# Per-head q/k mean-square sums moved to split float32r matmuls, with the scratch buffers around them re-homed

A Trainium2 kernel in raw Bass, reviewed for correctness before it was run.

## The reference

~~~python
import math
import jax, jax.numpy as jnp
from jax import lax
import numpy as np
D_MODEL = 1024
BATCH = 1
SEQ = 512
DEPTH = 2
DEC_BATCH = 8
DEC_SEQ = 1
PAST_LEN = 1024
PAGE_SIZE = 128
N_MIXERS = 2
N_CONV_LAYERS = (DEPTH + 1) // 2
N_ATTN_LAYERS = DEPTH // 2
SC_WIDTH = 3
GROUPS = ((128, 1), (512, 4), (2048, 16))
N_GROUPS = len(GROUPS)
H_SLOT = 8
HEAD_DIM = 64
ATTN_WIDTH = H_SLOT * HEAD_DIM
QKV_WIDTH = N_GROUPS * 3 * ATTN_WIDTH
N_BUCKETS = 32
MAX_DISTANCE = 2048
QB = 128
D_FF = 2816
FFN_CONV_WIDTH = 3
EPS = 1e-6
SCALE = HEAD_DIM ** -0.5
NEG = -1e30
kernel_name = 'hybrid_shortconv_dilated_swa_convffn_step'
def rmsnorm(x, g):
    xf = x.astype(jnp.float32)
    r = lax.rsqrt(jnp.mean(xf * xf, axis=-1, keepdims=True) + EPS)
    return (xf * r).astype(x.dtype) * g
def causal_dwconv(u, hist, w):
    width = w.shape[0]
    t = u.shape[1]
    uh = jnp.concatenate([hist.astype(u.dtype), u], axis=1)
    out = w[0] * uh[:, 0:t]
    for j in range(1, width):
        out = out + w[j] * uh[:, j:j + t]
    return out, uh[:, uh.shape[1] - (width - 1):]
def shortconv_mixer(h, hist, w_in, conv_w, w_out):
    bg, cg, xv = jnp.split(h @ w_in, 3, axis=-1)
    conv, new_hist = causal_dwconv(cg * xv, hist, conv_w)
    return (bg * conv) @ w_out, new_hist
def convffn(h, hist, w_gate, w_up, conv_w, conv_b, w_down):
    gconv, new_hist = causal_dwconv(h @ w_gate, hist, conv_w)
    return (jax.nn.silu(gconv + conv_b) * (h @ w_up)) @ w_down, new_hist
def project_qkv(h, w_qkv, q_norm, k_norm):
    b, t, _ = h.shape
    p = (h @ w_qkv).reshape(b, t, N_GROUPS, 3, H_SLOT, HEAD_DIM)
    q = rmsnorm(p[:, :, :, 0], q_norm)
    k = rmsnorm(p[:, :, :, 1], k_norm)
    v = p[:, :, :, 2]
    return q, k, v
def _t5_bucket(dist):
    exact = N_BUCKETS // 2
    n = np.asarray(dist, dtype=np.float32)
    large = exact + np.log(np.maximum(n, 1.0) / exact) / math.log(MAX_DISTANCE / exact) * (N_BUCKETS - exact)
    large = np.minimum(np.floor(large), N_BUCKETS - 1)
    return np.where(n < exact, n, large).astype(np.int32)
def _group_biases(rel_bias):
    out = []
    for g, (win, dil) in enumerate(GROUPS):
        bucket = _t5_bucket(dil * np.arange(win // dil + 1))
        out.append(jnp.take(rel_bias, bucket, axis=0)[:, g * H_SLOT:(g + 1) * H_SLOT].T)
    return out
def dilated_branch(q, span_k, span_v, idx, valid, bias):
    idx_c = np.maximum(idx, 0).astype(np.int32)
    kg = jnp.take(span_k, idx_c, axis=1)
    vg = jnp.take(span_v, idx_c, axis=1)
    logits = jnp.einsum('bqhd,bqkhd->bqhk', q, kg, preferred_element_type=jnp.float32) * SCALE
    logits = logits + bias.astype(jnp.float32)[None, None]
    logits = jnp.where(valid[None, :, None, :], logits, NEG)
    m = jnp.max(logits, axis=-1, keepdims=True)
    e = jnp.exp(logits - m)
    s = jnp.sum(e, axis=-1, keepdims=True)
    out = jnp.einsum('bqhk,bqkhd->bqhd', (e / s).astype(span_v.dtype), vg)
    lse = (m + jnp.log(s))[..., 0]
    return out, lse
def merge_groups(outs, lses):
    w = jax.nn.softmax(jnp.stack(lses, axis=0), axis=0)
    out = w[0][..., None].astype(outs[0].dtype) * outs[0]
    for g in range(1, len(outs)):
        out = out + w[g][..., None].astype(outs[g].dtype) * outs[g]
    return out
def dilated_attention_prompt(q, k, v, biases):
    b, t = q.shape[0], q.shape[1]
    pads = []
    for g, (win, dil) in enumerate(GROUPS):
        pw = ((0, 0), (win, 0), (0, 0), (0, 0))
        pads.append((jnp.pad(k[:, :, g], pw), jnp.pad(v[:, :, g], pw)))
    qi = np.arange(QB, dtype=np.int32)[:, None]
    def block(t0):
        qb = lax.dynamic_slice_in_dim(q, t0, QB, axis=1)
        outs, lses = [], []
        for g, (win, dil) in enumerate(GROUPS):
            back = dil * np.arange(win // dil + 1, dtype=np.int32)[None, :]
            span_k = lax.dynamic_slice_in_dim(pads[g][0], t0, win + QB, axis=1)
            span_v = lax.dynamic_slice_in_dim(pads[g][1], t0, win + QB, axis=1)
            valid = (t0 + jnp.asarray(qi - back, dtype=jnp.int32)) >= 0
            o, l = dilated_branch(qb[:, :, g], span_k, span_v, qi + win - back, valid, biases[g])
            outs.append(o)
            lses.append(l)
        return merge_groups(outs, lses)
    out = lax.map(block, jnp.arange(t // QB, dtype=jnp.int32) * QB)
    out = jnp.moveaxis(out, 0, 1).reshape(b, t, ATTN_WIDTH)
    new_cache = []
    for g, (win, dil) in enumerate(GROUPS):
        keep = min(win, t)
        new_cache.append(jnp.stack([k[:, t - keep:, g], v[:, t - keep:, g]], axis=2))
    return out, new_cache
def dilated_attention_sample(q, k, v, caches, biases):
    b, s = q.shape[0], q.shape[1]
    qi = np.arange(s, dtype=np.int32)[:, None]
    outs, lses, new_cache = [], [], []
    for g, (win, dil) in enumerate(GROUPS):
        cache = caches[g]
        keep = cache.shape[1]
        back = dil * np.arange(win // dil + 1, dtype=np.int32)[None, :]
        span_k = jnp.concatenate([cache[:, :, 0], k[:, :, g]], axis=1)
        span_v = jnp.concatenate([cache[:, :, 1], v[:, :, g]], axis=1)
        idx = keep + qi - back
        o, l = dilated_branch(q[:, :, g], span_k, span_v, idx, jnp.asarray(idx >= 0), biases[g])
        outs.append(o)
        lses.append(l)
        n = span_k.shape[1]
        new_cache.append(jnp.stack([span_k[:, n - keep:], span_v[:, n - keep:]], axis=2))
    return merge_groups(outs, lses).reshape(b, s, ATTN_WIDTH), new_cache
def setup_inputs(seed: int = 0) -> dict:
    key = jax.random.key(seed)
    ks = jax.random.split(key, 24)
    def nrm(k, shape, scale):
        return scale * jax.random.normal(k, shape, jnp.float32)
    buf = [min(win, PAST_LEN) for win, _ in GROUPS]
    return {
        'x_prompt': nrm(ks[0], (BATCH, SEQ, D_MODEL), 1.0),
        'x_sample': nrm(ks[1], (DEC_BATCH, DEC_SEQ, D_MODEL), 1.0),
        'state_sc_conv': nrm(ks[2], (N_CONV_LAYERS, DEC_BATCH, SC_WIDTH - 1, D_MODEL), 1.0),
        'cache_kv_d1': nrm(ks[3], (N_ATTN_LAYERS, DEC_BATCH, buf[0], 2, H_SLOT, HEAD_DIM), 1.0),
        'cache_kv_d4': nrm(ks[4], (N_ATTN_LAYERS, DEC_BATCH, buf[1], 2, H_SLOT, HEAD_DIM), 1.0),
        'cache_kv_d16': nrm(ks[5], (N_ATTN_LAYERS, DEC_BATCH, buf[2], 2, H_SLOT, HEAD_DIM), 1.0),
        'state_ffn_conv': nrm(ks[6], (DEPTH, DEC_BATCH, FFN_CONV_WIDTH - 1, D_FF), 1.0),
        'norm_mix': 1.0 + nrm(ks[7], (DEPTH, D_MODEL), 0.02),
        'norm_ffn': 1.0 + nrm(ks[8], (DEPTH, D_MODEL), 0.02),
        'sc_w_in': nrm(ks[9], (N_CONV_LAYERS, D_MODEL, 3 * D_MODEL), D_MODEL ** -0.5),
        'sc_conv_w': nrm(ks[10], (N_CONV_LAYERS, SC_WIDTH, D_MODEL), SC_WIDTH ** -0.5),
        'sc_w_out': nrm(ks[11], (N_CONV_LAYERS, D_MODEL, D_MODEL), D_MODEL ** -0.5),
        'attn_w_qkv': nrm(ks[12], (N_ATTN_LAYERS, D_MODEL, QKV_WIDTH), D_MODEL ** -0.5),
        'attn_q_norm': 1.0 + nrm(ks[13], (N_ATTN_LAYERS, HEAD_DIM), 0.02),
        'attn_k_norm': 1.0 + nrm(ks[14], (N_ATTN_LAYERS, HEAD_DIM), 0.02),
        'attn_w_out': nrm(ks[15], (N_ATTN_LAYERS, ATTN_WIDTH, D_MODEL), ATTN_WIDTH ** -0.5),
        'rel_bias': nrm(ks[16], (N_BUCKETS, N_GROUPS * H_SLOT), 0.5),
        'ffn_w_gate': nrm(ks[17], (DEPTH, D_MODEL, D_FF), D_MODEL ** -0.5),
        'ffn_w_up': nrm(ks[18], (DEPTH, D_MODEL, D_FF), D_MODEL ** -0.5),
        'ffn_conv_w': nrm(ks[19], (DEPTH, FFN_CONV_WIDTH, D_FF), FFN_CONV_WIDTH ** -0.5),
        'ffn_conv_b': nrm(ks[20], (DEPTH, D_FF), 0.02),
        'ffn_w_down': nrm(ks[21], (DEPTH, D_FF, D_MODEL), D_FF ** -0.5),
    }
def reference(x_prompt, x_sample, state_sc_conv, cache_kv_d1, cache_kv_d4, cache_kv_d16, state_ffn_conv,
              norm_mix, norm_ffn, sc_w_in, sc_conv_w, sc_w_out, attn_w_qkv, attn_q_norm, attn_k_norm,
              attn_w_out, rel_bias, ffn_w_gate, ffn_w_up, ffn_conv_w, ffn_conv_b, ffn_w_down):
    biases = _group_biases(rel_bias)
    xp, xs = x_prompt, x_sample
    bp = xp.shape[0]
    sample_caches = (cache_kv_d1, cache_kv_d4, cache_kv_d16)
    p_sc, s_sc, p_ffn, s_ffn = [], [], [], []
    p_kv = [[] for _ in range(N_GROUPS)]
    s_kv = [[] for _ in range(N_GROUPS)]
    for i in range(DEPTH):
        j = i // N_MIXERS
        hp = rmsnorm(xp, norm_mix[i])
        hs = rmsnorm(xs, norm_mix[i])
        if i % N_MIXERS == 0:
            zero = jnp.zeros((bp, SC_WIDTH - 1, D_MODEL), xp.dtype)
            mp, hist_p = shortconv_mixer(hp, zero, sc_w_in[j], sc_conv_w[j], sc_w_out[j])
            ms, hist_s = shortconv_mixer(hs, state_sc_conv[j], sc_w_in[j], sc_conv_w[j], sc_w_out[j])
            p_sc.append(hist_p)
            s_sc.append(hist_s)
        else:
            qp, kp, vp = project_qkv(hp, attn_w_qkv[j], attn_q_norm[j], attn_k_norm[j])
            op, cp = dilated_attention_prompt(qp, kp, vp, biases)
            qs, ks_, vs = project_qkv(hs, attn_w_qkv[j], attn_q_norm[j], attn_k_norm[j])
            os_, cs = dilated_attention_sample(qs, ks_, vs, [c[j] for c in sample_caches], biases)
            mp = op @ attn_w_out[j]
            ms = os_ @ attn_w_out[j]
            for g in range(N_GROUPS):
                p_kv[g].append(cp[g])
                s_kv[g].append(cs[g])
        xp = xp + mp
        xs = xs + ms
        hp = rmsnorm(xp, norm_ffn[i])
        hs = rmsnorm(xs, norm_ffn[i])
        zero_f = jnp.zeros((bp, FFN_CONV_WIDTH - 1, D_FF), xp.dtype)
        fp, fh_p = convffn(hp, zero_f, ffn_w_gate[i], ffn_w_up[i], ffn_conv_w[i], ffn_conv_b[i], ffn_w_down[i])
        fs, fh_s = convffn(hs, state_ffn_conv[i], ffn_w_gate[i], ffn_w_up[i], ffn_conv_w[i], ffn_conv_b[i], ffn_w_down[i])
        p_ffn.append(fh_p)
        s_ffn.append(fh_s)
        xp = xp + fp
        xs = xs + fs
    return (xp, xs,
            jnp.stack(p_sc, axis=0), jnp.stack(p_kv[0], axis=0), jnp.stack(p_kv[1], axis=0),
            jnp.stack(p_kv[2], axis=0), jnp.stack(p_ffn, axis=0),
            jnp.stack(s_sc, axis=0), jnp.stack(s_kv[0], axis=0), jnp.stack(s_kv[1], axis=0),
            jnp.stack(s_kv[2], axis=0), jnp.stack(s_ffn, axis=0))
_drawn_inputs = setup_inputs
def setup_inputs(seed=0):
    import zlib
    import numpy as np
    out = dict(_drawn_inputs(seed))
    spreads = {}
    factors = {'attn_q_norm': 8.0, 'attn_k_norm': 4.128, 'ffn_conv_b': 5.049}
    for name, (base, spread) in spreads.items():
        noise = np.random.default_rng([zlib.crc32(name.encode()), seed]).standard_normal(out[name].shape)
        drawn = base * np.exp(spread * noise) if base else spread * noise
        out[name] = __import__('jax').numpy.asarray(drawn.astype(out[name].dtype))
    for name, factor in factors.items():
        out[name] = (out[name] * factor).astype(out[name].dtype)
    return out
~~~

## The kernel before

This version passed the check below.

Parts that the change does not touch are left out, as marked.

~~~python
import math
from contextlib import ExitStack
import numpy as np
import concourse.bass as bass
from concourse import mybir
F32 = mybir.dt.float32
F32R = mybir.dt.float32r
ALU = mybir.AluOpType
ACT = mybir.ActivationFunctionType
AX_X = mybir.AxisListType.X
P = 128
D = 1024
DK = D // P
SEQ = 512
NS = 8
HALF = 260
HP = SEQ // 2
HS = NS // 2
FF = 2816
FK = FF // P
H = 8
DH = 64
AW = H * DH
NP_ = AW // P
NG = 3
GROUPS = ((128, 1), (512, 4), (2048, 16))
PAST = 1024
KEEP = tuple(min(w, PAST) for w, _ in GROUPS)
NBACK = tuple(min(w, PAST) // d for w, d in GROUPS)
SCOL = (0, NBACK[0], NBACK[0] + NBACK[1])
NEW = (2, 0, 1)
SK = (P, P, NBACK[2] + NG)
NSC = sum(NBACK) + NG
NB = 32
NEG = -1e30
BIG = 3.0e38
EPS = 1e-6
SCALE = DH ** -0.5
NCLS = 4
CW = SEQ + 2 + 3 * NS
CO = CW - 2
T0W = SEQ + NCLS - 1
TBW = T0W + 2 * P
V0 = 1024
VW = V0 + 512
PC_MIX, PC_FFN, PC_SCW = 0, 2 * DK, 4 * DK
PC_L = (7 * DK, 7 * DK + 4 * FK)
NPC = 7 * DK + 8 * FK
# ... lines 49 to 89 left out
class Chain:
# ... lines 91 to 93 left out
    def begin(self, it=0, per=0):
        self.it, self.per, self.local = it, per, 0
    def after(self, ins):
        ins.then_inc(self.sem, 1)
        self.local += 1
# ... lines 99 to 102 left out
def build(nc, x_prompt, x_sample, state_sc, cache1, cache4, cache16, state_ffn, norm_mix, norm_ffn, sc_w_in,
# ... lines 104 to 109 left out
    bias_vec = nc.dram_tensor("bias_vec", (H, VW), F32, kind="Internal").ap()
    new_rows = nc.dram_tensor("new_rows", (NP_, 3, NG, NS, P), F32, kind="Internal").ap()
    bias_tab = nc.dram_tensor("bias_tab", (H, P, TBW), F32, kind="Internal").ap()
    with ExitStack() as ctx:
        def sb(name, shape, dt=F32):
            return ctx.enter_context(nc.sbuf_tensor(name, shape, dt))
        def sem(name):
            return ctx.enter_context(nc.semaphore(name))
        x = sb("x", [P, DK, 2, HALF])
        with ExitStack() as same:
            hh = same.enter_context(nc.sbuf_tensor("hh", [P, DK, 2, HALF], F32R))
            hl = same.enter_context(nc.sbuf_tensor("hl", [P, DK, 2, HALF], F32R))
        held = sb("held", [P, 2 * DK * 2 * HALF])
        r = sb("r", [P, 2, HALF])
        ssq = sb("ssq", [P, 2, HALF])
        wraw = sb("wraw", [P, 4, DK, P])
        wh = [sb(f"wh{s}", [P, DK, P], F32R) for s in range(2)]
        wl = [sb(f"wl{s}", [P, DK, P], F32R) for s in range(2)]
        u = sb("u", [P, CW])
        cv = sb("cv", [P, CO])
        sv = sb("sv", [P, CO])
        sq = sv[:, 0:2 * HALF].rearrange("p (h n) -> p h n", h=2)
        y32 = sb("y32", [P, 2, HALF])
        t1 = sb("t1", [P, 2, HALF])
        params = sb("params", [P, NPC])
        hist_sc = sb("hist_sc", [P, 16, DK])
        hist_ffn = sb("hist_ffn", [P, 2, 16, FK])
        newh = sb("newh", [P, 18 * FK])
        newh_tok = sb("newh_tok", [P, 4 * P])
        ident = sb("ident", [P, P])
        rms_ones = sb("rms_ones", [P, P])
        head_ones = sb("head_ones", [P, P])
        gq = sb("gq", [P, 2])
        small = sb("small", [P, 16])
        ACTB = 2 * FK * 2 * HALF
        with ExitStack() as same:
            yh_r = same.enter_context(nc.sbuf_tensor("yh", [P, FK, 2, HALF], F32R))[:]
            yl_r = same.enter_context(nc.sbuf_tensor("yl", [P, FK, 2, HALF], F32R))[:]
        big = sb("big", [P, ACTB])
        yh = yh_r.bitcast(F32)
        NYT = NP_
        pos = [NYT * 2 * HALF]
        def attn(cols):
            o = pos[0]
            if o < FK * 2 * HALF < o + cols:
# ... lines 155 to 158 left out
        TT = SEQ + NS
        qka = attn(2 * 6 * SEQ).rearrange("p (u t n) -> p u t n", u=2, t=6)
        qk_t = attn(2 * TT).rearrange("p (t n) -> p t n", t=2)
        inv = attn(TT).rearrange("p (h n) -> p h n", h=2)
        v_t = attn(SEQ)
# ... lines 164 to 175 left out
        acc = ctx.enter_context(nc.psum_tensor("acc", [P, 2, 2, 512], F32))
        M = ctx.enter_context(nc.psum_tensor("M", [P, 2, 512], F32))
        N = ctx.enter_context(nc.psum_tensor("N", [P, 2, 512], F32))
# ... lines 179 to 210 left out
        silu_ready = sem("silu_ready")
        y_ready = sem("y_ready")
        yh_ready = sem("yh_ready")
        yl_ready = sem("yl_ready")
        rows_t = sem("rows_t")
        rows_tok = sem("rows_tok")
        vec_mm = sem("vec_mm")
        vec_sb = sem("vec_sb")
        vec_out = sem("vec_out")
        tab_out = sem("tab_out")
        tb_in = sem("tb_in")
        qk_ready = sem("qk_ready")
        qsq_ready = sem("qsq_ready")
        qms_ready = sem("qms_ready")
        inv_ready = sem("inv_ready")
        norm_ready = sem("norm_ready")
        s_ready = sem("s_ready")
        neg_ready = sem("neg_ready")
        e_ready = sem("e_ready")
        inv_sum = sem("inv_sum")
        p_ready0 = sem("p_ready0")
        p_ready1 = sem("p_ready1")
        pt_ready = sem("pt_ready")
        pt_kept = sem("pt_kept")
        o_ready = sem("o_ready")
# ... lines 236 to 279 left out
        DN_CUT = ((0, 8), (8, 15), (15, 22))
        def split_tiles(st, it, c):
            if (st is S_WO and it == 0) or (st is S_QKV and it == 1):
                return NP_ - 1
            return DK
        def kmajor(w):
            return w.rearrange("(k p) n -> p k n", p=P)
        SLOT = NS * P
        def free_slot(i):
            o = 6 * P + i * SLOT
            return held[:, o:o + SLOT].rearrange("p (b d) -> p b d", b=NS)
        def skey(ps, g):
            return free_slot(0) if ps == NP_ - 1 and g == 2 else skv[:, (0, 2, 0)[g]]
        def squery(ps, g):
            return free_slot(g) if ps == NP_ - 1 and g else skv[:, 1]
        def sval(ps, g):
            return skv[:, (1, 2, 0)[g]] if ps < NP_ - 1 else free_slot(NG + g)
        W = 2 * NS
        sl, lt = u[0:W, 2:2 + NSC], u[:, 2 + NSC:2 + NSC + NG * W].rearrange("p (g m) -> p g m", g=NG)
        se, pts = cv[0:W, 0:NSC], cv[:, NSC:NSC + NG * W].rearrange("p (g m) -> p g m", g=NG)
        hots = y32[0:NB].rearrange("p h n -> p (h n)")[:, 0:NSC + 2]
        rbs = newh[0:NB, 0:NG * NP_ * W].rearrange("p (g q b h) -> p g q b h", g=NG, q=NP_, b=NS)
        B0, B1 = acc[:, 1, 0], acc[:, 1, 1]
        OUT = slice(2 * P, 3 * P)
        wo_h = yh_r[:, NYT:NYT + 2].rearrange("p f h n -> p (f h n)")[:, 0:DK * P].rearrange("p (m n) -> p m n", m=DK)
        wo_l = yl_r[:, NYT:NYT + 2].rearrange("p f h n -> p (f h n)")[:, 0:DK * P].rearrange("p (m n) -> p m n", m=DK)
        o = (NYT + 2) * 2 * HALF
        wo_raw = big[:, o:o + DK * P].rearrange("p (m n) -> p m n", m=DK)
        xin = big[:, 0:4 * D].rearrange("p (t n) -> p t n", t=4)
        xs_in = big[0:NS, 4 * D:5 * D]
        mix_rows = big[0:2 * DK, 10 * D:10 * D + P]
        rows = big[:, 5 * D:5 * D + 10 * P].rearrange("p (t n) -> p t n", t=10)
        hotb = big[0:NB + 1, 5 * D + 10 * P:5 * D + 10 * P + VW]
        vec_sb_t = big[0:H, 8 * D:8 * D + VW]
        ytok = big[:, 0:4 * D].rearrange("p (s n) -> p s n", s=4)
        xs_c = big[:, 4 * D:4 * D + DK * NS].rearrange("p (k n) -> p k n", k=DK)
        ys_tok = big[0:NS, 5 * D:6 * D]
        OUT_ALL = 16 * (2 + 2 * 5 + 2 * NG + 9)
        PIECE = ((0, 1), (0, 2), (1, 1), (0, 3), (1, 2), (0, 4), (1, 4), (0, 6))
        def piece_bank(i):
            return (M[:, 0], M[:, 1], N[:, 0], N[:, 1], acc[:, 0, 0], acc[:, 0, 1], acc[:, 1, 0], acc[:, 1, 1])[i]
        block = ctx.enter_context(nc.Block())
        @block.sync
        def _(sp):
# ... lines 324 to 345 left out
            for i in range(2):
                hr = state_ffn[i].rearrange("b w (k p) -> (b w k) p", p=P)
                for j in range(3):
                    n = min(P, 16 * FK - j * P)
                    sp.dma_start(rows[0:n, 4 + 3 * i + j, :], hr[j * P:j * P + n, :]).then_inc(rows_in, 16)
            sp.dma_start(rb[0:NB, :], rel_bias).then_inc(rb_in, 16)
            sp.dma_start(hotb, hot).then_inc(rb_in, 16)
            for i in range(2):
# ... lines 354 to 451 left out
                    sp.wait_ge(samp_lt, 3 * ps + 2)
                    cache_rows(ps, 1, 1, skv[:, 2], skv_in[2])
                    sp.wait_ge(samp_prod, 3 * ps + 3)
                    cache_rows(ps, 0, 1, skv[:, 1], skv_in[1])
                    sp.wait_ge(samp_lt, 3 * ps + 3)
                    cache_rows(ps, 2, 1, skv[:, 0], skv_in[0])
                    fresh_rows(ps, 1, skv[:, 0], skv_in[0])
            for cc in range(6):
                weights(cc)
            for cc in range(9 * NP_):
                p, c = divmod(cc, 9)
                if cc == 1:
                    sp.wait_ge(yl_ready, DK + FK)
                    for g in range(NG):
                        n = SCOL[g] + NBACK[g] + (1 if g == 2 else 0)
                        sp.dma_start(hots[:, SCOL[g]:n], hot_s[:, g, SCOL[g]:n]).then_inc(hots_in, 16)
                    for g in range(2):
                        sp.dma_start(hots[:, NSC - 2 + 2 * g:NSC + 2 * g], hot_s[:, g, NSC - 2:NSC])                             .then_inc(hots_in, 16)
                if p:
                    sample_loads(p - 1, c)
                if c == 8:
                    if p == 0:
                        sp.wait_ge(tab_out, 48)
                        sp.wait_ge(chunk_used, S_QKV.chunk0 + 1)
                    else:
# ... lines 477 to 516 left out
        def _(pool):
            pool.memset(ident[:], 0.0).then_inc(pool_set, 1)
            pool.memset(rms_ones[:], 1.0 / D).then_inc(pool_set, 1)
            pool.memset(head_ones[:], 0.0).then_inc(pool_set, 1)
            pool.wait_ge(pool_set, 3)
            pool.affine_select(out=ident[:], in_=ident[:], compare_op=ALU.not_equal, fill=1.0, base=0,
                               pattern=[[-1, P]], channel_multiplier=1).then_inc(pool_set, 1)
            for i in range(2):
                pool.wait_ge(pool_set, 4 + i)
                s = slice(i * DH, i * DH + DH)
                pool.memset(head_ones[s, s], 1.0 / DH).then_inc(pool_set, 1)
            flat_in = [c.rearrange("l b n k h d -> (l b) (n k h d)") for c in caches]
            flat_out = [c.rearrange("l b n k h d -> (l b) (n k h d)") for c in s_kv]
# ... lines 530 to 543 left out
        GAIN = (PC_MIX, PC_FFN, PC_MIX + DK, PC_FFN + DK)
# ... lines 545 to 563 left out
        SUMS = {2: (0, 0), 3: (0, 1), 5: (0, 2), 6: (0, 3), 8: (0, 4), 0: (1, 5)}
        ROWS = {4: (0, 0), 7: (0, 1), 1: (1, 2)}
        def par(cc):
            return cc % 2 if cc < 9 else 0
        YOFF = (0, NP_)
        @block.scalar
        def _(act):
# ... lines 571 to 577 left out
            def split_hi(st, it, c):
                k = split_tiles(st, it, c)
                act.wait_ge(chunk_loaded[c % 4], st.loads(it, c))
                nc.scalar.activation(wh[c % 2][:, 0:k], wraw[:, c % 4, 0:k], ACT.Copy).then_inc(hi_done, 1)
            def step(st, it, c, last=False):
                g = st.chunk(it, c)
                act.wait_ge(chunk_used, g + 1)
# ... lines 585 to 588 left out
            def gained(norm, m, n):
# ... lines 590 to 597 left out
                nc.scalar.activation(sq, x[:, bass.ds(m, 1)].rearrange("p o h n -> p (o h) n"),
                                     ACT.Square).then_inc(sq_ready, 1)
            def rms(norm):
                act.wait_ge(ms_ready, 2 * norm + 2)
                ch.after(nc.scalar.activation(r[:], r[:], ACT.Ln))
                nc.scalar.activation(r[:], r[:], ACT.Exp, scale=-0.5).then_inc(r_ready, 1)
            def conv_act(v, f, hist, keep, nk, wcol, bcol):
# ... lines 605 to 618 left out
                nc.scalar.activation(k[:, 16:18].rearrange("p w o -> p (w o)"), u[:, SEQ:SEQ + 2],
                                     ACT.Copy).then_inc(rows_kept, 1)
            def y_hi(n, slot):
                act.wait_ge(y_ready, n + 1)
                nc.scalar.activation(yh_r[:, bass.ds(slot, 1)].rearrange("p o h n -> p (o h) n"), y32[:],
                                     ACT.Copy).then_inc(yh_ready, 1)
            nc.scalar.preload_act_table_set("natural_log_exp_and_others")
            act.wait_ge(params_ready, 1)
            for m in range(DK):
                if m % 2:
                    act.wait_ge(xt_ready, m + 1)
                    nc.scalar.activation(x[:, m, :, 0:HP], M[:, 1, :].rearrange("p (h n) -> p h n", h=2),
                                         ACT.Copy).then_inc(x_odd, 1)
                    act.wait_ge(x_odd, (m + 1) // 2)
                else:
# ... lines 634 to 638 left out
                act.wait_ge(ssq_ready, m + 1)
                nc.scalar.activation(sq if m else ssq[:], x[:, m], ACT.Square).then_inc(sq_ready, 1)
            step(S_IN, 0, 0)
            rms(0)
# ... lines 643 to 722 left out
            def scale_unit(n):
                act.wait_ge(inv_sum, n + 1)
                nc.scalar.activation(lg[1], lg[1], ACT.Copy, scale=small[:, 11:12]).then_inc(p_ready1, 1)
            def pt_copies(n, bank):
                act.wait_ge(pt_ready, 2 * n + 1)
                nc.scalar.activation(pt_g0[0], bank[:, 0, :], ACT.Copy).then_inc(pt_kept, 1)
                act.wait_ge(pt_ready, 2 * n + 2)
                nc.scalar.activation(pt_g12, B1, ACT.Copy).then_inc(pt_kept, 1)
                nc.scalar.activation(pt_g0[1], bank[:, 1, :], ACT.Copy).then_inc(pt_kept, 1)
            def head_rms(q):
                act.wait_ge(qms_ready, q + 1)
                if q:
                    act.wait_ge(norm_ready, q)
                ch.after(nc.scalar.activation(inv, N[:, :, 0:HALF], ACT.Ln, bias=small[:, 7:8]))
                nc.scalar.activation(inv, inv, ACT.Exp, scale=-0.5).then_inc(inv_ready, 1)
            def squares(q):
                act.wait_ge(qk_ready, q + 1)
                nc.scalar.activation(sq, qk_t[:, q % 2, :].rearrange("p (h n) -> p h n", h=2),
                                     ACT.Square).then_inc(qsq_ready, 1)
            def keep_kv(p, g):
                act.wait_ge(kv_ready, 3 * p + g + 1)
                if p >= 2:
                    act.wait_ge(kv_out, 16 * 9 * (p - 1))
                nc.scalar.activation(kv_tok[:, p % 2, g].rearrange("p t k d -> p k t d"),
                                     N[:].rearrange("p k (t d) -> p k t d", t=4), ACT.Copy).then_inc(kv_kept, 1)
            def keep_queries(ps, bank):
                act.wait_ge(rowq_t, ps + 1)
                if ps:
                    act.wait_ge(rowq_out, 16 * ps)
                nc.scalar.activation(row_q[:], bank[0:NG * NS, 0:P], ACT.Copy).then_inc(rowq_kept, 1)
            def pair_y(pair):
                act.wait_ge(o_kept, pair * NCLS + NCLS)
                dst = yh_r[:, pair, :, 0:HP]
                nc.scalar.activation(dst, o32[:].rearrange("p h n -> p (h n)")[:, 0:SEQ]
                                     .rearrange("p (h n) -> p h n", h=2), ACT.Copy).then_inc(yh_ready, 1)
            def sample_exp(ps):
                act.wait_ge(samp_m, ps + 1)
                nc.scalar.activation(se, sl, ACT.Exp, bias=small[0:W, 4:5], scale=-1.0,
                                     accum_out=small[0:W, 5:6]).then_inc(samp_e, 1)
            def sample_y(ps, bank):
                act.wait_ge(samp_v, ps + 1)
                for h2 in range(2):
                    s = slice(h2 * DH, h2 * DH + DH)
                    last = nc.scalar.activation(yh_r[s, ps, :, HP:HALF],
                                                bank[s, OUT][:, h2:W:2].rearrange("p (h n) -> p h n", h=2),
                                                ACT.Copy)
                last.then_inc(ys_hi, 1)
            for cc in range(9 * NP_):
                p, c = divmod(cc, 9)
                n = (p - 1) * NCLS + (c - 1) // 2
                if cc:
                    step(S_QKV, 0, cc - 1)
                if p == 1 and c == 2:
                    act.wait_ge(out_done, 16 * 7)
                if p and c == 0:
                    keep_queries(p - 1, M[:, 0])
                if p and c == 7:
                    sample_exp(p - 1)
                if p and c and c % 2 == 0:
                    pt_copies(n, M)
                if c in ROWS and p >= ROWS[c][0]:
                    keep_kv(p - ROWS[c][0], ROWS[c][1])
                if p and c % 2:
                    exp_unit(n, 0)
                    exp_unit(n, 1)
                    scale_unit(n)
                if c in SUMS and p >= SUMS[c][0]:
                    head_rms(6 * (p - SUMS[c][0]) + SUMS[c][1])
                if c % 3:
                    squares(6 * p + 2 * (c // 3) + c % 3 - 1)
                if p >= 2 and c == 0:
                    pair_y(p - 2)
                    sample_y(p - 2, B0)
            p, n0 = NP_ - 1, (NP_ - 1) * NCLS
            step(S_QKV, 0, 9 * NP_ - 1)
            head_rms(6 * NP_ - 1)
            keep_queries(p, M[:, 0])
            pair_y(p - 1)
            keep_kv(p, 2)
            sample_y(p - 1, B0)
            for j in range(NCLS):
                if j == 3:
# ... lines 805 to 811 left out
                if j == 2:
                    act.wait_ge(wo3_in, 16)
                    nc.scalar.activation(wo_h, wo_raw, ACT.Copy).then_inc(wo3_hi, 1)
            pair_y(p)
            sample_y(p, M[:, 1])
# ... lines 817 to 824 left out
            for i in (0, 1, 3, 5, None, 7):
                if i is None:
                    act.wait_ge(fin_ts, 1)
                    nc.scalar.activation(ys_tok[:, 0:D // 2], M[0:NS, 0, :], ACT.Copy).then_inc(fin_act, 1)
                else:
                    t, h2 = i % 4, i // 4
                    act.wait_ge(fin_t, i + 1)
                    nc.scalar.activation(ytok[:, t, h2 * D // 2:(h2 + 1) * D // 2], piece_bank(i),
                                         ACT.Copy).then_inc(fin_act, 1)
        @block.vector
        def _(dve):
            V = nc.vector
            ch = Chain(dve, dve_chain)
            def split_lo(st, it, c):
                dve.wait_ge(hi_done, st.chunk(it, c) + 1)
                k = split_tiles(st, it, c)
                V.tensor_tensor(wl[c % 2][:, 0:k], wraw[:, c % 4, 0:k], wh[c % 2][:, 0:k].bitcast(F32),
                                ALU.subtract).then_inc(split_done, 1)
            def splits(st, it, c, last=False):
                if last and c >= st.per_body - 2:
                    return
                for di, cc in ahead(st, c):
                    split_lo(st, it + di, cc)
            def gained(norm, m, n, last=False):
                hm = hh[:, bass.ds(m, 1)].rearrange("p o h n -> p (o h) n").bitcast(F32)
                xm = x[:, bass.ds(m, 1)].rearrange("p o h n -> p (o h) n")
                dve.wait_ge(h_ready, n + 1)
                V.scalar_tensor_tensor(out=hl[:, bass.ds(m, 1)].rearrange("p o h n -> p (o h) n"), in0=xm,
                                       scalar=params[:, bass.ds(m + GAIN[norm], 1)], in1=hm,
                                       op0=ALU.mult, op1=ALU.subtract).then_inc(hl_ready, 1)
                dve.wait_ge(sq_ready, n + 1)
                dve.wait_ge(ssq_ready, n + 1)
                V.tensor_tensor(ssq[:], ssq[:], sq, ALU.add).then_inc(ssq_ready, 1)
            def rms(norm):
                dve.wait_ge(ms_ready, 2 * norm + 1)
# ... lines 860 to 876 left out
            def y_lo(n, slot):
                dve.wait_ge(yh_ready, n + 1)
                V.tensor_tensor(yl_r[:, bass.ds(slot, 1)].rearrange("p o h n -> p (o h) n"), y32[:],
                                yh[:, bass.ds(slot, 1)].rearrange("p o h n -> p (o h) n"),
                                ALU.subtract).then_inc(yl_ready, 1)
                dve.wait_ge(yl_ready, n + 1)
            V.memset(small[:, 0:1], 0.0).then_inc(split_done, 4)
            V.memset(small[:, 7:8], EPS).then_inc(conv_done, 1)
            V.memset(u[:, 0:2], 0.0).then_inc(rows_kept, 1)
            V.memset(rb[NB:NB + 1, :], 1.0).then_inc(gain_ready, 1)
            V.memset(ssq[:], 0.0).then_inc(ssq_ready, 1)
            V.memset(small[:, 6:7], 0.0).then_inc(acc_free, 2)
            dve.wait_ge(setup_t, 1)
# ... lines 890 to 896 left out
            for m in range(DK):
# ... lines 898 to 903 left out
                V.scalar_tensor_tensor(out=hl[:, m], in0=x[:, m], scalar=params[:, PC_MIX + m:PC_MIX + m + 1],
                                       in1=hh[:, m].bitcast(F32), op0=ALU.mult, op1=ALU.subtract).then_inc(hl_ready, 1)
                if m == 0:
                    x_copy(2)
                dve.wait_ge(sq_ready, m + 1)
                dve.wait_ge(ssq_ready, m + 1)
                if m:
                    V.tensor_tensor(ssq[:], ssq[:], sq, ALU.add).then_inc(ssq_ready, 1)
                else:
                    dve.sem_inc(ssq_ready, 1)
# ... lines 914 to 918 left out
            for v in range(DK):
                it, j = v // 4, v % 4
                for c, dst in enumerate((bb[:], cc_[:], xx)):
# ... lines 922 to 927 left out
                    if v == 0 and c == 1:
# ... lines 929 to 931 left out
                        V.tensor_copy(hist_sc[:].rearrange("p x f -> p (x f)"), N[:, 0, 8 * FK:8 * FK + P])
                        V.tensor_copy(hist_ffn[:, 0].rearrange("p x f -> p (x f)"), N[:, 1, 0:16 * FK]) \
                            .then_inc(params_ready, 1)
                dve.wait_ge(acc_free, S_IN.tile(it, 3 * j + 2) + 3)
# ... lines 936 to 940 left out
                dve.wait_ge(conv_done, v + 2)
                ch.after(V.tensor_tensor(prompt(y32), prompt(bb), conv_prompt(cv), ALU.mult))
                ch.after(V.tensor_tensor(sample(y32), sample(bb), conv_rows(cv), ALU.mult))
                dve.sem_inc(y_ready, 1)
                y_lo(v, v)
                if v == 0:
                    dve.wait_ge(setup_t, 3)
                    V.tensor_copy(hist_ffn[:, 1].rearrange("p x f -> p (x f)"), N[:, 1, 0:16 * FK]) \
                        .then_inc(params_ready, 1)
            ch.end()
            dve.wait_ge(gains_in, 64)
            V.tensor_scalar(gq[:, 0:1], gq[:, 0:1], SCALE, None, ALU.mult).then_inc(gain_ready, 1)
            def rows_flush(n):
                dve.wait_ge(rows_t, n + 1)
                if n == 0:
                    V.tensor_copy(newh_tok[:, 0:P], N[:, 1, 0:P])
                    V.tensor_copy(newh_tok[0:16, P:2 * P], N[0:16, 1, P:2 * P]).then_inc(rows_tok, 1)
                else:
                    dve.wait_ge(out_done, 16 * (2 if n == 1 else 7 + 2 * NG))
                    nt = 18 * FK // 4
                    V.tensor_copy(newh_tok[0:nt, :], N[0:nt, 1, :]).then_inc(rows_tok, 1)
            for m in range(DK):
                it, c = m // 4, m % 4
                residual(S_OUT, it, c, c % 2, m, m + DK)
                splits(S_OUT, it, c)
# ... lines 966 to 1049 left out
            def tile_out(cc):
# ... lines 1051 to 1074 left out
                if p and g == 0:
                    dve.wait_ge(row_t, p)
                ch.after(V.tensor_tensor(new_row(p, 2, g).rearrange("p (h n) -> p h n", h=2), a[:, :, HP:HALF],
                                         sample(r), ALU.mult))
                dve.sem_inc(acc_free, 1)
            def normalise(p, i):
# ... lines 1081 to 1083 left out
                o = qka[:, p % 2, i, :]
                iv = inv.rearrange("p h n -> p (h n)")
                a, b = qk_t[:, q % 2, 0:SEQ], iv[:, 0:SEQ]
                if not (g == 0 and isk):
                    o = o.rearrange("p (c n) -> p n c", c=NCLS)
                    a = a.rearrange("p (n c) -> p n c", c=NCLS)
                    b = b.rearrange("p (n c) -> p n c", c=NCLS)
                V.scalar_tensor_tensor(out=o, in0=a, scalar=gq[:, isk:isk + 1], in1=b, op0=ALU.mult, op1=ALU.mult)
                if p and i < 2:
                    dve.wait_ge(*((row_t, p) if isk else (rowq_t, p)))
                V.scalar_tensor_tensor(out=new_row(p, isk, g), in0=qk_t[:, q % 2, SEQ:TT], scalar=gq[:, isk:isk + 1],
                                       in1=iv[:, SEQ:TT], op0=ALU.mult, op1=ALU.mult).then_inc(norm_ready, 1)
            def keep_rows(ps):
                dve.wait_ge(row_t, ps + 1)
                if ps:
                    dve.wait_ge(row_out, 16 * ps)
                V.tensor_copy(row_kv[:], B0[0:2 * NG * NS, OUT]).then_inc(row_kept, 1)
            def pair_y(pair):
                dve.wait_ge(yh_ready, pair + (DK + FK + 1))
                V.tensor_tensor(yl_r[:, pair, :, 0:HP], o32[:].rearrange("p h n -> p (h n)")[:, 0:SEQ]
                                .rearrange("p (h n) -> p h n", h=2), yh[:, pair, :, 0:HP],
                                ALU.subtract).then_inc(yl_ready, 1)
            def key_products(ps, g):
                if ps < NP_ - 1 or g == 0:
                    dve.wait_ge(skv_in[1], 80 * ps + (16, 32, 64)[g])
                else:
                    dve.wait_ge(last_q_in[g - 1], 16 * g)
                if ps < NP_ - 1 or g < 2:
                    dve.wait_ge(skv_in[(0, 2, 0)[g]], (80 * ps + 16, 32 * ps + 16, 80 * ps + 48)[g])
                else:
# ... lines 1114 to 1143 left out
            dve.wait_ge(rb_in, 32)
            dve.wait_ge(rows_t, 2)
            for b in range(NS):
                last = V.tensor_copy(rbs[:, :, :, b, :], rb[0:NB, :].rearrange("p (g q h) -> p g q h", g=NG, q=NP_))
            last.then_inc(samp_rb, 1)
            for cc in range(9 * NP_):
# ... lines 1150 to 1153 left out
                if p and c % 2:
                    unit_max(n, 0)
                    unit_max(n, 1)
                if p and c == 1:
                    keep_rows(p - 1)
                if cc:
                    splits(S_QKV, 0, cc - 1)
                if p and c % 2:
                    if c > 1:
                        unit_o(n - 1, B1)
                    unit_scale(n)
                    unit_inv(n)
                if p >= 2 and c == 0:
                    unit_o((p - 1) * NCLS - 1, B1)
                    pair_y(p - 2)
                if c in SUMS and p >= SUMS[c][0]:
                    normalise(p - SUMS[c][0], SUMS[c][1])
                if p and c == 1:
                    key_products(p - 1, 0)
                if p and c == 2:
                    key_sums(p - 1, 0)
                    key_products(p - 1, 1)
                if p and c == 4:
                    key_sums(p - 1, 1)
                    key_products(p - 1, 2)
# ... lines 1179 to 1183 left out
                if p and c == 8:
                    sample_pts(p - 1, B0)
                if p >= 2 and c == 0:
                    sample_y(p - 2, B0)
            def part_residual(m):
                xm = x[:, m]
                dve.wait_ge(chunk_used, S_WO.chunk(0, m) + 1)
                V.tensor_tensor(xm, acc[:, 0, :, 0:HALF], xm, ALU.add).then_inc(acc_free, 1)
            p, n0 = NP_ - 1, (NP_ - 1) * NCLS
            tile_out(9 * NP_ - 1)
            splits(S_QKV, 0, 9 * NP_ - 1)
            unit_o(n0 - 1, B1)
            normalise(p, 5)
            pair_y(p - 1)
            sample_y(p - 1, B0)
            for j in range(NCLS):
                n = n0 + j
                unit_max(n, 0)
                unit_max(n, 1)
                if j == 0:
                    keep_rows(p)
                if j == 3:
                    sample_norm(p)
                part_residual(2 * j)
                unit_scale(n)
# ... lines 1209 to 1212 left out
                if j == 3:
                    dve.wait_ge(wo3_hi, 1)
                    dve.wait_ge(kv_out, 16 * 9 * p)
                    V.tensor_tensor(wo_l, wo_raw, wo_h.bitcast(F32), ALU.subtract).then_inc(wo3_lo, 1)
                part_residual(2 * j + 1)
                splits(S_WO, 0, 2 * j + 1)
# ... lines 1219 to 1228 left out
            def last_residual(m):
                if m == 0:
                    dve.wait_ge(acc_free, S_WO.tile(0, DK) + 2)
# ... lines 1232 to 1254 left out
        def _(pe):
            T = nc.tensor
# ... lines 1257 to 1271 left out
            def free_acc(st, it, t, d=2):
                pe.wait_ge(acc_free, st.tile(it, t) + (3 - d))
# ... lines 1274 to 1284 left out
            def k_step(dst, c, k, xh, xl, first, last):
# ... lines 1286 to 1289 left out
                return ins
            pe.wait_ge(pool_set, 6)
            pe.wait_ge(mix_rows_in, 16)
            transpose(N[:, 1, 0:2 * DK], mix_rows)
# ... lines 1294 to 1322 left out
            k_step(acc[:, 1], 1, DK - 2, hh, hl, False, False)
            k_step(acc[:, 1], 1, DK - 1, hh, hl, False, True).then_inc(chunk_used, 1)
            mean_square(0)
            pe.wait_ge(split_done, 7)
# ... lines 1327 to 1352 left out
            for c in range(12):
                free_acc(S_IN, 1, c)
                products(S_IN, 1, c, c % 2, DK, hh, hl, 0, True, True)
            pe.wait_ge(yl_ready, DK - 1)
            for c in range(2):
                free_acc(S_OUT, 0, c)
                pe.wait_ge(split_done, S_OUT.chunk(0, c) + 5)
                for k in range(DK - 1):
                    k_step(acc[:, c], c, k, yh_r, yl_r, k == 0, False)
            pe.wait_ge(yl_ready, DK)
            for c in range(2):
                k_step(acc[:, c], c, DK - 1, yh_r, yl_r, False, True).then_inc(chunk_used, 1)
            pe.wait_ge(rows_kept, DK + 1)
            pe.wait_ge(params_ready, 3)
            transpose(N[:, 1, 0:P], newh[:, 0:P])
            transpose(N[0:16, 1, P:2 * P], newh[:, P:P + 16]).then_inc(rows_t, 1)
            pe.wait_ge(rb_in, 32)
            pe.wait_ge(gain_ready, 1)
# ... lines 1371 to 1383 left out
            def ffn(layer, gu, dn, y0, norm):
# ... lines 1385 to 1393 left out
                for j in range(4):
                    ins = transpose(N[0:nt, 1, j * P:(j + 1) * P], newh[:, j * nt:(j + 1) * nt])
                ins.then_inc(rows_t, 1)
                with pe.Fori(0, 2) as it:
                    for c in range(12):
# ... lines 1399 to 1402 left out
                        if c < 3:
                            waits[0] = lambda n=min(k1, FK - 1): pe.wait_ge(yl_ready, y0 + n)
                        if c == 2:
                            waits[FK - 1 - k0] = lambda: pe.wait_ge(yl_ready, y0 + FK)
                        products(dn, it, c, (c // 3) % 2, k1 - k0, yh_r, yl_r, k0, c % 3 == 0, c % 3 == 2, waits)
                pe.wait_ge(rows_tok, layer + 2)
# ... lines 1409 to 1438 left out
            def unit_values(n, bank):
# ... lines 1440 to 1445 left out
                for i in (1, 2):
                    for h2, s in enumerate(heads):
                        T.matmul(bank[s, OUT], v[:, i, cls, s], pt_g12[:, (2 * h2 + i - 1) * P:(2 * h2 + i) * P],
                                 start=(i == 1), stop=False)
                for t in range(4):
                    lo, hi = 32 * t, min(32 * t + 64, P)
                    for h2, s in enumerate(heads):
                        ins = T.matmul(bank[s, OUT][:, lo:hi], v[:, 0, t, s], pt_g0[h2][:, t * P + lo:t * P + hi],
                                       start=False, stop=(t == 3))
                ins.then_inc(o_ready, 1)
            def head_sums(q):
                pe.wait_ge(qsq_ready, q + 1)
                for h2 in range(2):
                    ins = T.matmul(N[:, h2, 0:HALF], head_ones[:], sq[:, h2, :], start=True, stop=True)
                ins.then_inc(qms_ready, 1)
            def n_read(p, c):
                if c in (3, 4, 6, 7, 0, 1):
                    pe.wait_ge(inv_ready, 6 * p + (-1 if c == 0 else 0 if c == 1 else 2 * (c // 3) - 1 + c % 3))
                elif p or c > 2:
                    pe.wait_ge(kv_kept, 3 * p + c // 3)
            def kv_transpose(p, g):
                pe.wait_ge(acc_free, S_QKV.tile(0, 9 * p + 3 * g + 2) + 3)
                for t in range(4):
                    transpose(N[:, 1, t * P:(t + 1) * P], v_t[:, t * P:(t + 1) * P])
                pe.wait_ge(norm_ready, 6 * p + 2 * g + 2)
                for t in range(4):
# ... lines 1472 to 1573 left out
            unit_logits(n0, lambda: row_transpose(p))
            pe.wait_ge(yl_ready, DK + FK + p)
            part_products(0)
            part_products(1)
# ... lines 1578 to 1592 left out
            sample_values(p, M[:, 1], 4, NS)
            pe.wait_ge(yl_ready, DK + FK + NP_)
            pe.wait_ge(ys_lo, NP_)
            pe.wait_ge(wo3_lo, 1)
# ... lines 1597 to 1616 left out
            pe.wait_ge(hl_ready, 4 * DK)
            k_step(acc[:, 0], 0, DK - 1, hh, hl, False, True).then_inc(chunk_used, 1)
            mean_square(3)
            for k in range(3, DK):
# ... lines 1621 to 1638 left out
_INS = ['x_prompt', 'x_sample', 'state_sc_conv', 'cache_kv_d1', 'cache_kv_d4', 'cache_kv_d16', 'state_ffn_conv',
        'norm_mix', 'norm_ffn', 'sc_w_in', 'sc_conv_w', 'sc_w_out', 'attn_w_qkv', 'attn_q_norm', 'attn_k_norm',
        'attn_w_out', 'rel_bias', 'ffn_w_gate', 'ffn_w_up', 'ffn_conv_w', 'ffn_conv_b', 'ffn_w_down']
_OUTS = [(1, SEQ, D), (NS, 1, D), (1, 1, 2, D)] + [(1, 1, min(w, SEQ), 2, H, DH) for w, _ in GROUPS] + \
    [(2, 1, 2, FF), (1, NS, 2, D)] + [(1, NS, k, 2, H, DH) for k in KEEP] + [(2, NS, 2, FF)]
def kernel(**inputs):
# ... lines 1645 to 1652 left out
    for name, a in given:
        a = _np.ascontiguousarray(a)
        arrays[f"in_{name}_dram"] = a
        args.append(nc.dram_tensor(f"in_{name}_dram", a.shape, _mybir.dt.from_np(a.dtype), kind="ExternalInput").ap())
    for i, shape in enumerate(_OUTS):
        args.append(nc.dram_tensor(f"out_{i}_dram", shape, F32, kind="ExternalOutput").ap())
# ... lines 1659 to 1662 left out
~~~

## The change

The per-head sum of squares used a plain fp32 matmul against `head_ones`. This version splits the squares into a float32r high part (ScalarE) and a float32r remainder (VectorE), then sums both with two accumulating float32r matmuls against `head_r`. To avoid two more work buffers, the high part shares memory with `y32` and the remainder with `ssq`. `hots` therefore moves to `newh`, `rbs` moves to the spent layer-0 part of `hist_ffn`, and `ssq` is zeroed again before the last norm.

~~~diff
--- before.py
+++ after.py
@@ -120,16 +120,20 @@
             hh = same.enter_context(nc.sbuf_tensor("hh", [P, DK, 2, HALF], F32R))
             hl = same.enter_context(nc.sbuf_tensor("hl", [P, DK, 2, HALF], F32R))
         held = sb("held", [P, 2 * DK * 2 * HALF])
         r = sb("r", [P, 2, HALF])
+        with ExitStack() as same:
+            sq_lo = same.enter_context(nc.sbuf_tensor("sq_lo", [P, 2, HALF], F32R))[:]
         ssq = sb("ssq", [P, 2, HALF])
         wraw = sb("wraw", [P, 4, DK, P])
         wh = [sb(f"wh{s}", [P, DK, P], F32R) for s in range(2)]
         wl = [sb(f"wl{s}", [P, DK, P], F32R) for s in range(2)]
         u = sb("u", [P, CW])
         cv = sb("cv", [P, CO])
         sv = sb("sv", [P, CO])
         sq = sv[:, 0:2 * HALF].rearrange("p (h n) -> p h n", h=2)
+        with ExitStack() as same:
+            sq_hi = same.enter_context(nc.sbuf_tensor("sq_hi", [P, 2, HALF], F32R))[:]
         y32 = sb("y32", [P, 2, HALF])
         t1 = sb("t1", [P, 2, HALF])
         params = sb("params", [P, NPC])
         hist_sc = sb("hist_sc", [P, 16, DK])
@@ -138,8 +142,9 @@
         newh_tok = sb("newh_tok", [P, 4 * P])
         ident = sb("ident", [P, P])
         rms_ones = sb("rms_ones", [P, P])
         head_ones = sb("head_ones", [P, P])
+        head_r = sb("head_r", [P, P], F32R)
         gq = sb("gq", [P, 2])
         small = sb("small", [P, 16])
         ACTB = 2 * FK * 2 * HALF
         with ExitStack() as same:
@@ -219,8 +224,9 @@
         vec_out = sem("vec_out")
         tab_out = sem("tab_out")
         tb_in = sem("tb_in")
         qk_ready = sem("qk_ready")
+        qsq_hi = sem("qsq_hi")
         qsq_ready = sem("qsq_ready")
         qms_ready = sem("qms_ready")
         inv_ready = sem("inv_ready")
         norm_ready = sem("norm_ready")
@@ -296,10 +302,11 @@
             return skv[:, (1, 2, 0)[g]] if ps < NP_ - 1 else free_slot(NG + g)
         W = 2 * NS
         sl, lt = u[0:W, 2:2 + NSC], u[:, 2 + NSC:2 + NSC + NG * W].rearrange("p (g m) -> p g m", g=NG)
         se, pts = cv[0:W, 0:NSC], cv[:, NSC:NSC + NG * W].rearrange("p (g m) -> p g m", g=NG)
-        hots = y32[0:NB].rearrange("p h n -> p (h n)")[:, 0:NSC + 2]
-        rbs = newh[0:NB, 0:NG * NP_ * W].rearrange("p (g q b h) -> p g q b h", g=NG, q=NP_, b=NS)
+        hots = newh[0:NB, 0:NSC + 2]
+        rbs = hist_ffn[0:NB, 0].rearrange("p x f -> p (x f)")[:, 0:NG * NP_ * W] \
+            .rearrange("p (g q b h) -> p g q b h", g=NG, q=NP_, b=NS)
         B0, B1 = acc[:, 1, 0], acc[:, 1, 1]
         OUT = slice(2 * P, 3 * P)
         wo_h = yh_r[:, NYT:NYT + 2].rearrange("p f h n -> p (f h n)")[:, 0:DK * P].rearrange("p (m n) -> p m n", m=DK)
         wo_l = yl_r[:, NYT:NYT + 2].rearrange("p f h n -> p (f h n)")[:, 0:DK * P].rearrange("p (m n) -> p m n", m=DK)
@@ -460,9 +467,9 @@
                 weights(cc)
             for cc in range(9 * NP_):
                 p, c = divmod(cc, 9)
                 if cc == 1:
-                    sp.wait_ge(yl_ready, DK + FK)
+                    sp.wait_ge(rows_t, 2)
                     for g in range(NG):
                         n = SCOL[g] + NBACK[g] + (1 if g == 2 else 0)
                         sp.dma_start(hots[:, SCOL[g]:n], hot_s[:, g, SCOL[g]:n]).then_inc(hots_in, 16)
                     for g in range(2):
@@ -736,10 +743,12 @@
                 ch.after(nc.scalar.activation(inv, N[:, :, 0:HALF], ACT.Ln, bias=small[:, 7:8]))
                 nc.scalar.activation(inv, inv, ACT.Exp, scale=-0.5).then_inc(inv_ready, 1)
             def squares(q):
                 act.wait_ge(qk_ready, q + 1)
-                nc.scalar.activation(sq, qk_t[:, q % 2, :].rearrange("p (h n) -> p h n", h=2),
-                                     ACT.Square).then_inc(qsq_ready, 1)
+                if q:
+                    act.wait_ge(qms_ready, q)
+                ch.after(nc.scalar.activation(sq, qk_t[:, q % 2, :].rearrange("p (h n) -> p h n", h=2), ACT.Square))
+                nc.scalar.activation(sq_hi, sq, ACT.Copy).then_inc(qsq_hi, 1)
             def keep_kv(p, g):
                 act.wait_ge(kv_ready, 3 * p + g + 1)
                 if p >= 2:
                     act.wait_ge(kv_out, 16 * 9 * (p - 1))
@@ -781,16 +790,21 @@
                 if p and c and c % 2 == 0:
                     pt_copies(n, M)
                 if c in ROWS and p >= ROWS[c][0]:
                     keep_kv(p - ROWS[c][0], ROWS[c][1])
+                q = 6 * p + 2 * (c // 3) + c % 3 - 1
+                if c in (1, 4, 7):
+                    squares(q)
                 if p and c % 2:
                     exp_unit(n, 0)
+                    if c == 5:
+                        squares(q)
                     exp_unit(n, 1)
                     scale_unit(n)
                 if c in SUMS and p >= SUMS[c][0]:
                     head_rms(6 * (p - SUMS[c][0]) + SUMS[c][1])
-                if c % 3:
-                    squares(6 * p + 2 * (c // 3) + c % 3 - 1)
+                if c in (2, 8) or c == 5 and not p:
+                    squares(q)
                 if p >= 2 and c == 0:
                     pair_y(p - 2)
                     sample_y(p - 2, B0)
             p, n0 = NP_ - 1, (NP_ - 1) * NCLS
@@ -949,8 +963,10 @@
                         .then_inc(params_ready, 1)
             ch.end()
             dve.wait_ge(gains_in, 64)
             V.tensor_scalar(gq[:, 0:1], gq[:, 0:1], SCALE, None, ALU.mult).then_inc(gain_ready, 1)
+            dve.wait_ge(pool_set, 6)
+            V.tensor_copy(head_r[:], head_ones[:])
             def rows_flush(n):
                 dve.wait_ge(rows_t, n + 1)
                 if n == 0:
                     V.tensor_copy(newh_tok[:, 0:P], N[:, 1, 0:P])
@@ -1092,8 +1108,11 @@
                 if p and i < 2:
                     dve.wait_ge(*((row_t, p) if isk else (rowq_t, p)))
                 V.scalar_tensor_tensor(out=new_row(p, isk, g), in0=qk_t[:, q % 2, SEQ:TT], scalar=gq[:, isk:isk + 1],
                                        in1=iv[:, SEQ:TT], op0=ALU.mult, op1=ALU.mult).then_inc(norm_ready, 1)
+            def squares_lo(q):
+                dve.wait_ge(qsq_hi, q + 1)
+                V.tensor_tensor(sq_lo, sq, y32[:], ALU.subtract).then_inc(qsq_ready, 1)
             def keep_rows(ps):
                 dve.wait_ge(row_t, ps + 1)
                 if ps:
                     dve.wait_ge(row_out, 16 * ps)
@@ -1162,8 +1181,10 @@
                     if c > 1:
                         unit_o(n - 1, B1)
                     unit_scale(n)
                     unit_inv(n)
+                if c % 3:
+                    squares_lo(6 * p + 2 * (c // 3) + c % 3 - 1)
                 if p >= 2 and c == 0:
                     unit_o((p - 1) * NCLS - 1, B1)
                     pair_y(p - 2)
                 if c in SUMS and p >= SUMS[c][0]:
@@ -1192,8 +1213,10 @@
             p, n0 = NP_ - 1, (NP_ - 1) * NCLS
             tile_out(9 * NP_ - 1)
             splits(S_QKV, 0, 9 * NP_ - 1)
             unit_o(n0 - 1, B1)
+            dve.wait_ge(qms_ready, 6 * NP_)
+            V.memset(ssq[:], 0.0)
             normalise(p, 5)
             pair_y(p - 1)
             sample_y(p - 1, B0)
             for j in range(NCLS):
@@ -1455,9 +1478,10 @@
                 ins.then_inc(o_ready, 1)
             def head_sums(q):
                 pe.wait_ge(qsq_ready, q + 1)
                 for h2 in range(2):
-                    ins = T.matmul(N[:, h2, 0:HALF], head_ones[:], sq[:, h2, :], start=True, stop=True)
+                    T.matmul(N[:, h2, 0:HALF], head_r[:], sq_hi[:, h2, :], start=True, stop=False)
+                    ins = T.matmul(N[:, h2, 0:HALF], head_r[:], sq_lo[:, h2, :], start=False, stop=True)
                 ins.then_inc(qms_ready, 1)
             def n_read(p, c):
                 if c in (3, 4, 6, 7, 0, 1):
                     pe.wait_ge(inv_ready, 6 * p + (-1 if c == 0 else 0 if c == 1 else 2 * (c // 3) - 1 + c % 3))
~~~

## The check

The check is the build for the chip, then a run in the instruction-level simulator with its race detector on. The run must end, and the outputs must be finite and agree with the reference within bounds. The ways it can end:

A. it passes
B. a data race: two accesses to the same memory (SBUF, PSUM or DRAM) that nothing orders, a PSUM bank conflict among them
C. a semaphore race: a wait that different increments can meet, or an increment or clear that is not ordered with a wait and can change what the wait sees
D. deadlock or hang: instructions wait on each other for ever, whether the build finds the cycle, the simulator stops, or the run times out
E. NaN or inf turns up in an output or on the way
F. wrong values: finite, but they differ from the reference by more than the check allows
G. a read of memory that was never written or still holds another tile's data, or an access out of bounds
H. the build refuses the kernel: no space, an operand or instruction that the hardware rules do not allow, or a check of the builder such as low-precision accumulation
I. the chip stops the program with an error

## The review, before the run

**Aliases.** `sq_lo` and `sq_hi` are allocated in a closed `ExitStack`, and an equal-sized `ssq` or `y32` follows at once. This is the pattern already used for `hh`/`hl`/`held` and `yh`/`yl`/`big`. `squares_lo` depends on the overlap being exact, because it reads `y32[:]` to obtain the high part. Equal shapes and stack-like release give the same address.

**sq, sq_hi, sq_lo across q.** The chain for one q has four steps:
- ACT squares and copies, raising `qsq_hi` to q+1.
- DVE subtracts, raising `qsq_ready` to q+1.
- PE sums, raising `qms_ready` to q+1.
- ACT's `squares(q+1)` waits `qms_ready` for q+1.

So `sq`, `sq_hi` and `sq_lo` are rewritten only after PE has read both halves and DVE has read `sq`. The read of `sq` that follows its write on ScalarE goes through `ch.after`. Each semaphore has one producing engine and gets 24 increments.

**First and last use of the borrowed memory.**
- `y32` was last read by the layer-0 FFN on ACT and DVE. `squares(0)` waits `qk_ready`, which DVE raises later in its order.
- `ssq` was read by mean square 2, which finished before any QKV tile was scaled.
- At the end, `dve.wait_ge(qms_ready, 6 * NP_)` precedes `V.memset(ssq[:], 0.0)`, so the last norm starts from zero.
- The memset has no increment of its own. The Trainium skill's VectorE page says program order alone does not protect a same-engine read-after-write. Here `normalise(p, 5)` raises `norm_ready` afterwards. PE consumes that before the logits DVE waits on, long before `ssq` is added to.

**hots and rbs.**
- `hots` needs 128+128+64+3+2 = 325 columns, and `newh` has 396. The five DMAs cover 0–321, 321–323 and 323–325.
- `rows_t` ≥ 2 means PE has finished transposing the layer-0 `newh`. The next `newh` writer is the layer-1 FFN, after the sample matmuls.
- `rbs` needs 192 columns, and `hist_ffn[:, 0]` has 352. DVE still waits `rows_t` 2, after the layer-0 history has been consumed. Layer 1 has its own half.
- No visible attention code still uses `y32` for anything else. `o32` spans all partitions and could not have shared it with the old `hots`.

**head_r.** DVE copies it after `pool_set` 6, which is exactly the six Pool increments. PE first reads it after a later DVE increment. The value 1/64 is exact.

**Deadlock, by chunk.**
- At c=2 and 8, and at c=5 with p=0, `squares` follows a `head_rms` that already waits for the same `qms_ready` value.
- At c=1, 4 and 7 the needed sum belongs to the previous chunk, and `head_rms` there has already waited for it.
- At c=5 with p≥1, `squares(6p+3)` sits between the two `exp_unit` calls and needs `head_sums(6p+2)` from PE in the same chunk. That sum needs `squares_lo(6p+2)` from c=4 and `kv_kept` ≥ 3p+1 from c=4. Neither needs the second exponential.
- The exception would be PE transposing this unit's probabilities before the sum. `pt_copies` for the unit comes at the next even chunk, which argues against that.
- On DVE, `squares_lo` follows `unit_inv`, while ACT has issued `squares` before or between the exponentials. No cycle appears.

The c=5 placement deserves the least trust, because PE's loop body is not shown.

**PSUM and numerics.** Each bank of `N` gets one start and one stop matmul in sequence, with no second open group in the bank. The Trainium skill's PSUM page says the first matmul's flag clears its own bank only. The 260 columns fit a bank. High plus rounded remainder keeps nearly fp32 accuracy, so the Ln/Exp inverse norm moves by about rounding error.

**Build.** The matmul operands are produced as F32R, as `wh` and `wl` are. New space is 512 bytes per partition for `head_r`, with one new semaphore. The visible buffers total about 199 KB, so it should fit, though hidden allocations are not counted.

Chances: A 79%, B 5%, C 1%, D 7%, E 1%, F 3%, G 1%, H 3%, I 0%.

Forecast: A.

## The result

The version read memory that it had not written, or went out of bounds.

~~~text
RuntimeError: Attempt to read data for sbuf tensor y32 (id: 22) accessed memory that's potentially conflicting with
  - sq_hi (line 135, 
~~~

## The repair

A later version passed the same check. Against the failing version:

~~~diff
--- before.py
+++ after.py
@@ -1105,19 +1105,19 @@
                     a = a.rearrange("p (n c) -> p n c", c=NCLS)
                     b = b.rearrange("p (n c) -> p n c", c=NCLS)
                 V.scalar_tensor_tensor(out=o, in0=a, scalar=gq[:, isk:isk + 1], in1=b, op0=ALU.mult, op1=ALU.mult)
                 if p and i < 2:
                     dve.wait_ge(*((row_t, p) if isk else (rowq_t, p)))
                 V.scalar_tensor_tensor(out=new_row(p, isk, g), in0=qk_t[:, q % 2, SEQ:TT], scalar=gq[:, isk:isk + 1],
                                        in1=iv[:, SEQ:TT], op0=ALU.mult, op1=ALU.mult).then_inc(norm_ready, 1)
             def squares_lo(q):
                 dve.wait_ge(qsq_hi, q + 1)
-                V.tensor_tensor(sq_lo, sq, y32[:], ALU.subtract).then_inc(qsq_ready, 1)
+                V.tensor_tensor(sq_lo, sq, sq_hi.bitcast(F32), ALU.subtract).then_inc(qsq_ready, 1)
             def keep_rows(ps):
                 dve.wait_ge(row_t, ps + 1)
                 if ps:
                     dve.wait_ge(row_out, 16 * ps)
                 V.tensor_copy(row_kv[:], B0[0:2 * NG * NS, OUT]).then_inc(row_kept, 1)
             def pair_y(pair):
                 dve.wait_ge(yh_ready, pair + (DK + FK + 1))
                 V.tensor_tensor(yl_r[:, pair, :, 0:HP], o32[:].rearrange("p h n -> p (h n)")[:, 0:SEQ]
                                 .rearrange("p (h n) -> p h n", h=2), yh[:, pair, :, 0:HP],
~~~

## Why

The failing line is in `squares_lo`:

`V.tensor_tensor(sq_lo, sq, y32[:], ALU.subtract).then_inc(qsq_ready, 1)`

It means to read the high part of the squares. That high part is written by ScalarE under another name, in `squares`:

`nc.scalar.activation(sq_hi, sq, ACT.Copy).then_inc(qsq_hi, 1)`

`sq_hi` is allocated in an `ExitStack` that closes before `y32 = sb("y32", [P, 2, HALF])`. Both have shape `[P, 2, HALF]` in a 4-byte type, 2080 bytes per partition, so `y32` is meant to take the bytes just released. The names are two separate tensors to the simulator. The message says a read of `y32` touched memory "potentially conflicting with" `sq_hi`, so the two overlap and the read under `y32` was refused.

By the code, the first such read is `squares_lo(0)`, at p = 0, c = 1, where 6·0 + 2·0 + 1 − 1 = 0. ScalarE runs `squares(0)`, writes `sq_hi` and raises `qsq_hi` to 1. VectorE passes `dve.wait_ge(qsq_hi, q + 1)` and reads `y32[:]`. The write is complete and the read is ordered after it, so this is no race. What is refused is reading, as `y32`, bytes last written as `sq_hi`.

Overlap alone is not refused. The earlier version passed with `hh`/`hl` over `held` and `yh`/`yl` over `big`. Wherever the shown code of that version reads a float32r high part as fp32, it reads the tensor that was written: `hh[:, m].bitcast(F32)`, `wh[c % 2][:, 0:k].bitcast(F32)`, `yh = yh_r.bitcast(F32)`, `wo_h.bitcast(F32)`. The other borrowed buffer, `ssq`, is rewritten by `V.memset(ssq[:], 0.0)` under its own name after its loan as `sq_lo`.

The repair changes one operand, `y32[:]` to `sq_hi.bitcast(F32)`, and nothing else. The read now goes through the tensor that owns the bytes, with the type still viewed as F32 for the subtraction. That version passed, which pins the fault to this operand. The aliasing, the semaphores, the moved `hots` and `rbs`, `head_r` and the placement of `squares` are all untouched by the repair and pass with it.

If the two tensors start at the same address, the arithmetic is the same before and after, and the repair satisfies the tracking without changing data. It also removes the dependence on that equality.

The message is cut off and names no instruction or trip. It shows an overlap, not equal start addresses. That the first refusal falls in `squares_lo(0)` is read from the code.

## On a chip

Probably only the checker objects: the Trainium skill's page "SBUF — State Buffer" describes an operand as a start address with steps and counts, and the wait on `qsq_hi` orders the read after the write. With equal start addresses, which the equal shapes suggest but no output shows, the chip would read the intended bytes. A different offset would give a wrong remainder; neither case was run on a chip.

## The review in hindsight

The review looked straight at the faulty read and passed it: "`squares_lo` depends on the overlap being exact, because it reads `y32[:]` to obtain the high part. Equal shapes and stack-like release give the same address." It treated the read as a question of addresses and never asked under which tensor the simulator holds those bytes.

The step before it, "This is the pattern already used for `hh`/`hl`/`held` and `yh`/`yl`/`big`", compared only the allocation. The shown uses differ: where a high part there is read as fp32, it is read through its own tensor with `.bitcast(F32)`, as in `wo_h.bitcast(F32)` and `yh = yh_r.bitcast(F32)`. Setting the new subtraction beside `V.tensor_tensor(wo_l, wo_raw, wo_h.bitcast(F32), ALU.subtract)` would have shown the odd operand.

G got 1%, while the review named the c = 5 placement as the part deserving the least trust. The repaired version passes with that placement, the semaphore chain, the buffer moves and the space unchanged.

## What to carry to other kernels

When two tensors share memory through a closed allocation scope, check every read for the name under which the bytes were last written; equal shapes and a correct wait did not satisfy the simulator here. To view the same bytes in another type, use a bitcast of the tensor that was written. When a memory loan ends, wait for the borrower's last reader and rewrite the bytes under the old name before reading them, as `dve.wait_ge(qms_ready, 6 * NP_)` and the `ssq` memset do here. When a change follows an existing pattern, compare the reads as well as the allocation.
